# A change to a kernel

A Trainium2 kernel in raw Bass. Each change is traced through the code before it is run; then its result is given, and at the end why.

## The inputs

From the reference program:

~~~python
D_MODEL = 1024
BATCH = 1
SEQ = 1024
DEPTH = 1
N_BRANCHES = 4
BRANCH_WIDTH = D_MODEL // 4
RMS_EPS = 1e-6
CONV_WIDTH = 4
GLA_HEADS = 4
GLA_DV = BRANCH_WIDTH // GLA_HEADS
GLA_DK = GLA_DV // 2
GLA_RANK = 16
GLA_GATE_NORM = 16.0
GLA_CHUNK = 64
GLA_QK_W = GLA_HEADS * GLA_DK
GLA_V_W = GLA_HEADS * GLA_DV
LRU_WIDTH = BRANCH_WIDTH
LRU_BLOCKS = 4
LRU_C = 8.0
DIFF_HEADS = 4
DIFF_DV = BRANCH_WIDTH // DIFF_HEADS
DIFF_DH = DIFF_DV // 2
DIFF_QK_W = DIFF_HEADS * 2 * DIFF_DH
DIFF_V_W = DIFF_HEADS * DIFF_DV
Q_BLOCK = 128
GDN_HEADS = 4
GDN_DK = BRANCH_WIDTH // GDN_HEADS
GDN_DV = BRANCH_WIDTH // GDN_HEADS
GDN_CHUNK = 64
GDN_QK_W = GDN_HEADS * GDN_DK
GDN_V_W = GDN_HEADS * GDN_DV
IN_SPLITS = (GLA_QK_W, GLA_QK_W, GLA_V_W, GLA_V_W, 2 * GLA_RANK,
             LRU_WIDTH, LRU_WIDTH,
             DIFF_QK_W, DIFF_QK_W, DIFF_V_W,
             2 * GDN_QK_W + GDN_V_W, GDN_V_W, 4 * GDN_HEADS)
D_IN = sum(IN_SPLITS)
MEM_LEN = 256
XATTN_HEADS = 4
TOP_K = 2
~~~

The reference program's inputs, by name, type and shape:

~~~text
x: float32 [1, 1024, 1024]
mem: float32 [1, 256, 1024]
mix_norm: float32 [1, 1024]
w_in: float32 [1, 1024, 3120]
gla_lr_up: float32 [1, 2, 16, 128]
gla_lr_bias: float32 [1, 2, 128]
gla_norm: float32 [1, 64]
lru_conv_w: float32 [1, 4, 256]
lru_conv_b: float32 [1, 256]
lru_w_a: float32 [1, 2, 4, 64, 64]
lru_b_a: float32 [1, 2, 256]
lru_w_x: float32 [1, 2, 4, 64, 64]
lru_b_x: float32 [1, 2, 256]
lru_lambda: float32 [1, 2, 256]
diff_lq1: float32 [1, 32]
diff_lk1: float32 [1, 32]
diff_lq2: float32 [1, 32]
diff_lk2: float32 [1, 32]
diff_norm: float32 [1, 64]
gdn_conv_w: float32 [1, 4, 768]
gdn_a_log: float32 [1, 2, 4]
gdn_dt_bias: float32 [1, 2, 4]
gdn_norm: float32 [1, 64]
merge_w: float32 [1, 4, 1024, 1024]
merge_b: float32 [1, 4, 1024]
branch_up: float32 [1, 4, 256, 1024]
mix_out: float32 [1, 1024, 1024]
xattn_norm: float32 [1, 1024]
mem_norm: float32 [1, 1024]
xattn_wq: float32 [1, 1024, 1024]
xattn_wkv: float32 [1, 1024, 2048]
xattn_wo: float32 [1, 1024, 1024]
moe_norm: float32 [1, 1024]
moe_w_group: float32 [1, 1024, 4]
moe_b_group: float32 [1, 4]
moe_w_expert: float32 [1, 1024, 32]
moe_b_expert: float32 [1, 32]
moe_w1: float32 [1, 32, 1024, 512]
moe_w3: float32 [1, 32, 1024, 512]
moe_w2: float32 [1, 32, 512, 1024]
final_norm: float32 [1024]
~~~

## The kernel

This version passes the check below. Parts that the changes do not touch are left out, as marked.

~~~python
import math
from contextlib import ExitStack
import concourse.bass as bass
from concourse import mybir
P = 128
T = 1024
D = 1024
KT = D // P
TT = T // P
NH = 4
WS = 256.0
GSCALE = 1 / 16
# ... lines 13 to 26 left out
AX = mybir.AxisListType
# ... lines 28 to 49 left out
    def mark(self, *key):
        self.n += 1
        assert key not in self.found, (self.name, key)
        self.found[key] = self.n
        return self.sem, 1
    def at(self, *key):
        if self.known is None:
            return self.sem, 1
        return self.sem, self.known[self.name][key]
    def last(self):
        return self.sem, self.n
def plan_panels(A):
# ... lines 62 to 66 left out
        panels.append(dict(name=name, parts=parts, nk=nk, groups=groups))
# ... lines 68 to 74 left out
    def merge(i):
        mw = kview(A["merge_w"][i])
        up = kview(A["branch_up"][i])
# ... lines 78 to 110 left out
def plan_schedule(panels):
    order = []
    at = [0]
    index = {p["name"]: i for i, p in enumerate(panels)}
    def parts_of(kind):
        return 1 if kind[0] == "up" else 4
    def conv_all(i):
        order.extend(("conv", i, j) for j in range(panels[i]["nk"] // 2))
    def dense(*names, between=()):
        parts = []
        for n in names:
            i = index[n]
            assert i == at[0], (n, panels[at[0]]["name"])
            at[0] += 1
            groups = panels[i]["groups"]
            total = sum(parts_of(k) for k in groups)
            chunks = panels[i + 1]["nk"] // 2 if i + 1 < len(panels) else 0
            made = p = 0
            for g, kind in enumerate(groups):
                for part in range(parts_of(kind)):
                    steps = []
                    while made < chunks and made * total * 3 <= p * chunks * 4:
                        steps.append(("conv", i + 1, made))
                        made += 1
                    steps.append(("mm", i, g, part))
# ... lines 136 to 141 stand in the diff
            if step is not None:
                order.append(step)
            elif parts:
                order.extend(parts.pop(0))
        for steps in parts:
            order.extend(steps)
    def spread(steps, names):
        total = sum(parts_of(k) for n in names for k in panels[index[n]]["groups"])
        mixed, put = [], 0
        for j, step in enumerate(steps):
            mixed.append(step)
            while put < total * (j + 1) // len(steps):
                mixed.append(None)
                put += 1
        return mixed
    def norm(which, n):
        order.append(("norm_stats", which, n))
        for tt in range(n):
            order.append(("norm_tile", which, tt))
    merge = lambda i: [f"merge{i}{q}" for q in range(4)]
    norm("x", TT)
    conv_all(0)
    dense("lx", "lg")
    order.append(("lru_pre",))
# ... lines 166 to 169 left out
    for d in range(2):
        for name in ("pre", "sp", "scan", "exp", "mul", "kt"):
# ... lines 172 to 175 left out
    dense(*merge(1), between=gla)
    dense("gog", "dq", "dk", "dv", between=[None] * 16 + [("fin", "gla")] + [None] * 12 + [("fin_tr", "gla")])
# ... lines 178 to 182 left out
    dense(*merge(0), between=diff)
# ... lines 184 to 190 left out
        for part in range(9):
            gdn += [("gdn", i, part)] + [None] * (3, 1, 0, 1, 0, 0, 1, 0, 3)[part]
            if part == 3 and i + 1 < TT:
                gdn += [("gdn_kb", i + 1)]
# ... lines 195 to 215 stand in the diff
    schedule = plan_schedule(panels)
    counters = {}
# ... lines 218 to 225 left out
    with ExitStack() as ctx:
        def sem(name):
            return ctx.enter_context(nc.semaphore(name))
        def counter(name):
            if name not in counters:
                counters[name] = Counter(sem(name), name, known)
            return counters[name]
# ... lines 233 to 254 left out
        at = [0]
# ... lines 256 to 264 left out
        H = (f16(take(4096), KT, T), f16(take(4096), KT, T))
        H_OFF = at[0] - 8192
        MG_OFF = take(8192)
        merged = f32(MG_OFF, KT, T)
# ... lines 269 to 275 left out
        BR = take(0)
        BR_N = 52992 - BR
        X = f32(BR + 8192, TT, D)
        MP = (f16(BR, KT, T), f16(BR + 4096, KT, T))
        XH = [f32(BR + 16384 + 1024 * s, D) for s in range(2)]
        SQ = f32(BR + 18432, D)
        sc0 = small
        def scol(n):
            nonlocal sc0
            sc0 += n
            assert sc0 <= 3840
# ... lines 287 to 292 stand in the diff
        fin_r = scol(32)
        MEMT = (f16(MG_OFF, KT, 256), f16(MG_OFF + 1024, KT, 256))
        MEM = f32(MG_OFF + 2048, 2, D)
        XK = (f16(MG_OFF + 4096, KT, 256), f16(MG_OFF + 5120, KT, 256))
# ... lines 297 to 303 stand in the diff
        LXP = SB[:, o:o + 2056].rearrange("p (a b) -> p a b", b=1028)
        LU = f32(o + 2056, 2, T)
# ... lines 306 to 322 left out
        LRUP = scol(256)
        g_em, g_ee, g_eem, g_mid, g_end = (scol(TT) for _ in range(5))
# ... lines 325 to 462 left out
        pe_mm = counter("pe_mm")
# ... lines 464 to 471 left out
        g_of = {k: n for n, k in enumerate(kind_of)}
# ... lines 473 to 476 left out
        x_again = sem("x_again")
# ... lines 478 to 481 left out
        LAST_MM = len(kind_of) - 1
# ... lines 483 to 512 left out
        def make_hi(e, m, half):
            act = nc.scalar
            act.wait_ge(w_in[m][half], 16 * e + 16)
            if half == 0:
                after(act, pe_used[m], (1, 1, 2)[m] * e)
            nc.scalar.activation(half_of(XW[m][0], half), half_of(XLAND[m], half), ACT.Copy, scale=WS).then_inc(w_hi[m], 1)
        def make_lo(e, m, half):
            nc.vector.wait_ge(w_hi[m], 2 * e + half + 1)
            nc.vector.scalar_tensor_tensor(half_of(XW[m][1], half), half_of(XLAND[m], half), WS, half_of(XW[m][0], half),
                                           ALU.mult, ALU.subtract).then_inc(w_lo[m], 1)
# ... lines 523 to 529 left out
        def _(pe):
            for step in schedule:
                what = step[0]
                if what == "mm":
# ... lines 534 to 541 left out
                    if part == 0 and kind[0] == "mix" and g == 0:
                        pe.wait_ge(*counter("vec_pair").at("merged", KT - 1))
                    if part == 0 and kind[0] in ("wk", "wv") and g == 0:
                        pe.wait_ge(*counter("vec_norm").at("mem", "lo", 1))
                    if part == 0 and kind[0] == "wq" and g == 0:
                        pe.wait_ge(*counter("vec_norm").at("x1", "lo", TT - 1))
                    if part == 0 and kind[0] == "wo" and g == 0:
                        pe.wait_ge(*counter("vec_xattn").at("o", 2 * NH - 1))
                    if n == 0 and part == 0:
                        pe.wait_ge(*counter("vec_norm").at("x", "lo", TT - 1))
# ... lines 552 to 560 left out
                    if part == (0 if kind[0] == "up" else 3):
                        mm.then_inc(*pe_mm.mark(n))
                elif what == "norm_tile":
# ... lines 564 to 572 left out
                    elif which in ("x1", "x2"):
                        pe.wait_ge(*v.at("mem", "lo", 1))
# ... lines 575 to 580 left out
                elif what == "lru_dir":
                    d, t = step[1:]
                    q, a = counter("pe_lru"), counter("act_lru")
                    if d + t == 0:
                        pe.wait_ge(*counter("vec_lru").at("u", 1))
                        pe.wait_ge(par_in, 16 * N_PAR)
                        pe.wait_ge(*counter("vec_norm").at("x", "lo", TT - 1))
# ... lines 588 to 590 left out
                    for gate in range(2):
# ... lines 592 to 594 left out
                        mm.then_inc(*q.mark("gate", d, t, gate))
                elif what == "gla_pre":
                    d = step[1]
                    q, a, v = counter("pe_gla"), counter("act_gla"), counter("vec_gla")
                    pe.wait_ge(*counter("act_evac").at(g_of["glr", 0, 1]))
# ... lines 600 to 617 left out
                elif what == "gla_s":
# ... lines 619 to 622 left out
                    if i == 0:
                        pe.wait_ge(*v.at("qbd", d))
                        pe.wait_ge(*a.at("ktm", d, 1))
                        pe.wait_ge(*counter("act_evac").at(g_of["gv", 3]))
# ... lines 627 to 664 left out
                elif what == "diff_qk":
# ... lines 666 to 668 left out
                    if u == 0:
                        pe.wait_ge(*counter("act_evac").at(g_of["dv", 3]))
# ... lines 671 to 702 left out
                elif what == "gdn_ss":
                    s = step[1]
                    q, v, a = counter("pe_gdn"), counter("vec_gdnp"), counter("act_gdnp")
                    if s != "nv":
# ... lines 707 to 710 left out
                        for j in range(4):
                            nc.tensor.matmul(PS[:, 2 + j, :], bd64, NSQ[:, j // 2, (j % 2) * 512:(j % 2) * 512 + 512],
                                             start=True, stop=True).then_inc(*q.mark("ss", s, j))
                elif what == "gdn_tm":
# ... lines 715 to 717 left out
                    if s != "nq":
                        pe.wait_ge(*(v.at("norm", "nk") if s == "nk" else a.at("silu", "nv")))
# ... lines 720 to 735 left out
                elif what == "gdn":
                    i, part = step[1:]
                    q, v, a, po = (counter(f"{e}_gdn") for e in ("pe", "vec", "act", "pool"))
                    for d in range(2):
# ... lines 740 to 780 left out
                        else:
# ... lines 782 to 786 left out
                            mm.then_inc(*q.mark("wk", i, d))
                    for d in range(2):
# ... lines 789 to 802 left out
                        elif part == 8:
# ... lines 804 to 806 left out
                            pe.wait_ge(*a.at("wk", i, d))
# ... lines 808 to 815 left out
                    if part == 8:
                        for d in range(2):
# ... lines 818 to 826 left out
                            for h in range(NH):
                                mm = nc.tensor.matmul(PS[:, 2 + 3 * d, h * 64:h * 64 + 64], NQT[d][:, h, :],
# ... lines 829 to 840 stand in the diff
                        if g and j % 2 == 0:
                            for jj in range(2):
                                pe.wait_ge(*a.at("p", g - 1, j + jj))
                        for k in range(2):
                            for x, y in ((0, 0), (0, 1), (1, 0)):
                                mm = nc.tensor.matmul(PS[:, 2 + j // 2, (j % 2) * 256:(j % 2) * 256 + 256],
                                                      XQ[x][:, 2 * h + k, tt * P:tt * P + P], XK[y][:, 2 * h + k, :],
# ... lines 848 to 853 stand in the diff
                        pe.wait_ge(*v.at("pn", g, j // 2))
# ... lines 855 to 860 stand in the diff
                    for j in range(2):
                        for m in range(2):
# ... lines 863 to 867 left out
                elif what == "router":
# ... lines 869 to 873 left out
                    for b in range(2):
                        pe.wait_ge(*counter("act_norm").at("x2", "hi", tt, b))
                    for k in range(KT):
                        mm = nc.tensor.matmul(PS[:, 6, 36 * tt:36 * tt + 36], H3[:, k, tt * P:tt * P + P], WR[:, k, :],
                                              start=k == 0, stop=k == KT - 1)
# ... lines 879 to 884 left out
            nc.tensor.matmul(PS[:, 6, 0:NE], ones, r_at, start=True, stop=True).then_inc(*q.mark("count"))
# ... lines 886 to 907 left out
            def up(e, s, n):
# ... lines 909 to 925 left out
            def period(e, s, n):
                up(e, s, n)
# ... lines 928 to 932 left out
            def block_beyond(e, j):
                x_tr(e, 0, j + NE // 2)
                up(e, 0, j + NE // 2)
# ... lines 936 to 941 left out
        def _(sp):
            for step in schedule:
                if step[0] == "conv":
# ... lines 945 to 947 left out
                    if c >= NLAND:
                        sp.wait_ge(*vec_lo.at(c - NLAND))
                    for src, k0, c0 in panels[i]["parts"]:
# ... lines 951 to 958 stand in the diff
                        for half in range(2):
                            sp.dma_start(half_of(XLAND[m], half), half_of(WSRC[m][:, 0], half)).then_inc(w_in[m][half], 16)
                elif step[0] == "norm_tile" and step[1] == "x2":
                    tt = step[2]
                    sp.wait_ge(*counter("vec_norm").at("x2", "xh", tt))
                    sp.dma_start(XH_D[tt * P:tt * P + P, :], XH[tt % 2]).then_inc(xhat_out[tt % 2], 16)
            sp.wait_ge(*counter("vec_norm").at("x2", "xh", TT - 1))
            sp.dma_start(gain_row, A["gains"][4].partition_broadcast(P)).then_inc(gain_in, 16)
            def load(e, m, done):
                for half in range(2):
                    sp.wait_ge(w_lo[m], 2 * done - 1 + half)
                    sp.dma_start(half_of(XLAND[m], half).unsqueeze(1), WSRC[m][:, bass.ds(e, 1), half * (KT, KT, KE)[m] // 2:(half + 1) * (KT, KT, KE)[m] // 2])\
# ... lines 971 to 977 left out
            def load_beyond(e, j):
                expert = sp.value_load(OVI[0:1, bass.ds(j, 1)], min_val=0, max_val=NE - 1)
# ... lines 980 to 982 left out
            sp.wait_ge(*counter("vec_route").at("gates"))
            beyond(sp, load_beyond)
            for tt in range(TT):
                sp.wait_ge(*counter("vec_final").at("out", tt))
                sp.dma_start(out[tt * P:tt * P + P, :], XH_OUT[tt]).then_inc(out_done, 16)
            sp.wait_ge(out_done, 16 * TT)
# ... lines 989 to 995 left out
        def _(act):
# ... lines 997 to 1001 left out
            for step in schedule:
                what = step[0]
                if what == "conv":
# ... lines 1005 to 1007 left out
                    if j == 0 and i >= 2:
                        act.wait_ge(*pe_mm.at(last_group[i - 2]))
# ... lines 1010 to 1012 left out
                elif what == "evac":
                    i, g = step[1:]
                    n = gid[i, g]
                    kind = kind_of[n]
# ... lines 1017 to 1023 stand in the diff
                        if n == g_of["gate", 1, 0, 0]:
                            act.wait_ge(par_in, 16 * N_PAR)
# ... lines 1026 to 1028 left out
                    elif name in ("wk", "wv", "wq"):
                        if name == "wk" and g == 0:
                            act.wait_ge(*counter("vec_pair").at("merged", KT - 1))
                        if n == g_of["wq", 0, 0]:
                            act.wait_ge(*pe_mm.at(g_of["mix", 3, 3]))
                        if name == "wq":
                            dst = XQ[0][:, kind[1], kind[2] * 512:kind[2] * 512 + 512]
                            src = bank
                        else:
                            src = bank.rearrange("p (a b) -> p a b", a=2)
# ... lines 1039 to 1045 stand in the diff
                        elif name == "nba":
                            dst, src = NBA_, bank[:, 0:P]
                        elif name == "glr":
# ... lines 1049 to 1075 left out
                elif what == "norm_stats":
                    which, n = step[1:]
                    a = counter("act_norm")
                    if which == "x":
                        S.dma_start(gain_row, A["gains"][0].partition_broadcast(P)).then_inc(gain_in, 16)
                        for tt in range(TT):
                            S.dma_start(X[:, tt, :], A["x"][tt * P:tt * P + P, :]).then_inc(x_in[tt], 16)
                        src = X
                    elif which == "mem":
                        act.wait_ge(*counter("vec_pair").at("merged", KT - 1))
                        act.wait_ge(*counter("pool_merge").at(g_of["up", 3, KT - 1, 1]))
                        act.wait_ge(*counter("vec_evac").at(g_of["up", 3, KT - 1, 1]))
                        S.dma_start(gain_row, A["gains"][1].partition_broadcast(P)).then_inc(gain_in, 16)
                        S.dma_start(MEM[:, 0, :], A["mem"][0:P, :]).then_inc(x_in[0], 16)
                        S.dma_start(MEM[:, 1, :], A["mem"][P:2 * P, :]).then_inc(x_in[1], 16)
                        src = MEM
                    else:
# ... lines 1093 to 1109 stand in the diff
                    S.activation(norm_r[:, 0:n], norm_r[:, 0:n], ACT.Exp, scale=-0.5).then_inc(*a.mark(which, "r"))
                elif what == "norm_tile":
                    which, tt = step[1:]
                    dst = {"x": H, "mem": MEMT, "x1": H2, "x2": (H3,)}[which]
                    a = counter("act_norm")
                    act.wait_ge(*counter("pe_norm").at(which, "tr", tt))
                    if which == "mem" and tt == 0:
                        act.wait_ge(*counter("vec_pair").at("merged", KT - 1))
                    for b in range(2):
# ... lines 1119 to 1126 stand in the diff
                    act.wait_ge(*counter("vec_lru").at("nabs"))
                    S.activation(l_e, l_t, ACT.Exp).then_inc(*a.mark("e"))
                elif what == "lru_dir":
# ... lines 1130 to 1132 left out
                    act.wait_ge(*q.at("gate", d, t, 0))
                    if k:
                        dp, tp = divmod(k - 1, 2)
# ... lines 1136 to 1139 left out
                    act.wait_ge(*q.at("gate", d, t, 1))
# ... lines 1141 to 1148 left out
                elif what == "lru_fin":
                    a, v = counter("act_lru"), counter("vec_lru")
                    act.wait_ge(*counter("act_evac").at(g_of["lg", 1, 1]))
# ... lines 1152 to 1186 left out
                elif what == "fin":
# ... lines 1188 to 1199 left out
                    S.activation(f["tmp"], f["o"], ACT.Square).then_inc(*a.mark("sq", br))
                    if f["gate"] is not None:
                        act.wait_ge(*counter("act_evac").at(g_of[{"gla": "gog", "gdn": "nz"}[br], 3]))
                        S.activation(f["gate"], f["gate"], ACT.Silu).then_inc(*a.mark("silu", br))
                    act.wait_ge(*v.at("ss", br))
# ... lines 1205 to 1207 left out
                elif what == "fin_tr":
# ... lines 1209 to 1211 left out
                    if br != "gla":
                        act.wait_ge(*pe_mm.at(g_of["up", {"diff": 1, "gdn": 0}[br], KT - 1, 1]))
# ... lines 1214 to 1248 left out
                elif what == "gdn_silu":
# ... lines 1250 to 1254 left out
                    if s != "nv":
                        act.wait_ge(*a.last())
                        if s == "nk":
                            act.wait_ge(*v.at("norm", "nq"))
                        S.activation(NSQ, dst, ACT.Square).then_inc(*a.mark("sq", s))
                elif what == "gdn_ss":
                    s = step[1]
                    a, v, q = counter("act_gdnp"), counter("vec_gdnp"), counter("pe_gdn")
                    if s != "nv":
                        for j in range(4):
                            act.wait_ge(*q.at("ss", s, j))
                            if j == 0:
                                act.wait_ge(*q.at("ss", s, 3))
# ... lines 1268 to 1279 left out
                elif what == "gdn_scal":
                    a, v = counter("act_gdnp"), counter("vec_gdnp")
                    ba = NBA_.rearrange("p (c k d h) -> p k d c h", c=TT, k=2, d=2)
                    act.wait_ge(*counter("act_evac").at(g_of["nba", 0]))
# ... lines 1284 to 1292 left out
                elif what == "gdn":
                    i, part = step[1:]
                    a, v, q = (counter(f"{e}_gdn") for e in ("act", "vec", "pe"))
                    for d in range(2):
# ... lines 1297 to 1305 left out
                        elif part == 8:
                            act.wait_ge(*q.at("wk", i, d))
                            S.activation(NWK[d], PS[:, 2 + 3 * d, 0:256].rearrange("p (t n) -> p t n", t=2), ACT.Copy, scale=-1.0)\
                                .then_inc(*a.mark("wk", i, d))
                    if part == 8 and i < 4:
                        for d in range(2):
# ... lines 1312 to 1327 stand in the diff
                        act.wait_ge(*v.at("mx", g, j // 2))
                        if j == 0 and g >= 2:
                            act.wait_ge(*q.at("t", g - 2))
# ... lines 1331 to 1341 stand in the diff
                        S.activation(XO[0][:, 2 * h + j, half * 512:half * 512 + 512], PS[:, 6 + j, :], ACT.Copy)\
                            .then_inc(*a.mark("o", g, j))
# ... lines 1344 to 1394 left out
            for tt in range(TT):
                act.wait_ge(*v.at("sum", tt))
                S.activation(YG[1][:, tt, :], X[:, tt, :], ACT.Square, accum_out=f_ss[:, tt:tt + 1]).then_inc(*a.mark("sq", tt))
# ... lines 1398 to 1402 left out
        def _(dve):
# ... lines 1404 to 1423 left out
            for step in schedule:
# ... lines 1425 to 1433 left out
                elif what == "evac":
# ... lines 1435 to 1440 left out
                    if name == "up":
                        first = kind[1] == 1
# ... lines 1443 to 1445 left out
                        dve.wait_ge(*pe_mm.at(n))
                        if not first:
                            dst = SG[2 + o % 2]
                            if n >= 4 and kind_of[n - 4][0] == "up" and kind_of[n - 4][1] != 1:
                                dve.wait_ge(*counter("pool_merge").at(n - 4))
                            elif o >= 34 and n >= 4 and kind_of[n - 4][0] != "up":
                                prev = [m for m in range(n) if kind_of[m][0] == "up"][-2]
                                dve.wait_ge(*counter("pool_merge").at(prev))
                        V.scalar_tensor_tensor(dst, bank, 1 / WS, SG[o % 2], ALU.mult, ALU.mult).then_inc(*e.mark(n))
                    elif name in ("mix", "wo"):
                        dve.wait_ge(*pe_mm.at(n))
                        if n == g_of["mix", 0, 0]:
                            dve.wait_ge(x_again, 16 * TT)
                        xs = X[:, 2 * kind[2]:2 * kind[2] + 2, kind[1] * 256:kind[1] * 256 + 256]
                        V.scalar_tensor_tensor(xs, bank.rearrange("p (a b) -> p a b", a=2), 1 / WS, xs, ALU.mult, ALU.add)\
                            .then_inc(*e.mark(n))
                    elif name in ("wk", "wv", "wq"):
                        dve.wait_ge(*counter("act_evac").at(n))
                        if name == "wq":
                            hi, lo = (XQ[s][:, kind[1], kind[2] * 512:kind[2] * 512 + 512] for s in range(2))
                            src = bank
                        else:
                            q = kind[1]
                            src = bank.rearrange("p (a b) -> p a b", a=2)
# ... lines 1470 to 1475 stand in the diff
                    src = MEM if which == "mem" else X
                    dst = {"x": H, "mem": MEMT, "x1": H2, "x2": None}[which]
# ... lines 1478 to 1480 left out
                    if tt >= 2:
                        dve.wait_ge(*counter("pe_norm").at(which, "tr", tt - 2))
                        if which == "x2":
# ... lines 1484 to 1486 left out
                    for b in range(0 if which == "x2" else 2):
                        dve.wait_ge(*a.at(which, "hi", tt, b))
                        ts = slice(tt * P, tt * P + P)
                        V.tensor_tensor(dst[1][:, 4 * b:4 * b + 4, ts],
# ... lines 1491 to 1498 stand in the diff
                    lam = cols[:, C_LAM:C_LAM + 4]
                    V.tensor_scalar(l_q, lam, -1.0, None, ALU.mult).then_inc(*v.mark("neg"))
# ... lines 1501 to 1506 left out
                    V.tensor_tensor(l_s, l_s, l_q, ALU.add).then_inc(*v.mark("sp"))
# ... lines 1508 to 1510 left out
                    dve.wait_ge(*counter("act_evac").at(g_of["lx", 1, 1]))
# ... lines 1512 to 1553 left out
                elif what == "gla_scan":
# ... lines 1555 to 1558 left out
                    V.scalar_tensor_tensor(TA, TA, 0.0, TB, ALU.max, ALU.add).then_inc(*v.mark("sp", d))
# ... lines 1560 to 1621 left out
                elif what == "fin":
# ... lines 1623 to 1627 left out
                    V.tensor_reduce(fin_ss, t3, AX.X, ALU.add).then_inc(*v.mark("ss", br))
# ... lines 1629 to 1632 left out
                    if f["scale"] != 1.0:
                        V.scalar_tensor_tensor(o3, o3, f["scale"], bc(gain.unsqueeze(1), P, 32, 64), ALU.mult, ALU.mult)\
                            .then_inc(*v.mark("g" if f["gate"] is not None else "done", br))
                    else:
                        V.tensor_tensor(o3, o3, bc(gain.unsqueeze(1), P, 32, 64), ALU.mult).then_inc(*v.mark("g", br))
                    if f["gate"] is not None:
                        dve.wait_ge(*a.at("silu", br))
                        dve.wait_ge(*v.last())
                        V.tensor_tensor(f["o"], f["o"], f["gate"], ALU.mult).then_inc(*v.mark("done", br))
# ... lines 1642 to 1650 left out
                elif what == "diff_pre":
# ... lines 1652 to 1656 left out
                    V.tensor_reduce(d_lam[:, 0:2], dots, AX.X, ALU.add).then_inc(*v.mark("dots"))
# ... lines 1658 to 1703 left out
                    V.tensor_copy(DAT[u % 2][:, 4:8, :], PS[:, 6, :].rearrange("p (k n) -> p k n", k=4)).then_inc(*v.mark("at", u, 1))
                elif what == "gdn_conv":
# ... lines 1706 to 1709 left out
                    dve.wait_ge(*counter("act_evac").at(g_of[s, 1, 1]))
                    if s != "nv":
                        dve.wait_ge(*counter("pool_gdnp").at(*(("pad",) if s == "nq" else ("pad", 1))))
                    if s == "nv":
                        dve.wait_ge(*v.at("norm", "nk"))
# ... lines 1715 to 1721 left out
                elif what == "gdn_norm":
# ... lines 1723 to 1725 left out
                    if s != "nv":
                        dve.wait_ge(*a.at("rn", s))
                        V.tensor_tensor(dst, dst, NSQ, ALU.mult).then_inc(*v.mark("norm", s))
                elif what == "gdn_scal":
# ... lines 1730 to 1734 left out
                    dve.wait_ge(*counter("act_evac").at(g_of["nba", 0]))
# ... lines 1736 to 1743 left out
                    V.scalar_tensor_tensor(n_t[0], n_t[0], 0.0, n_la, ALU.max, ALU.add).then_inc(*v.mark("sp"))
# ... lines 1745 to 1757 left out
                elif what == "gdn":
# ... lines 1759 to 1795 left out
                    if part == 8:
                        for d in range(2):
# ... lines 1798 to 1804 left out
                                    .then_inc(*v.mark(*(("state", i, d) if t else ("state0", i, d))))
                            if i >= 4:
# ... lines 1807 to 1818 stand in the diff
                        if g >= 2 and j == 0:
                            dve.wait_ge(*a.at("p", g - 2, 3))
                        V.tensor_reduce(x_mx[g % 2][:, 2 * j:2 * j + 2], PS[:, 2 + j, :].rearrange("p (a b) -> p a b", a=2), AX.X, ALU.max)\
                            .then_inc(*v.mark("mx0", g, j))
# ... lines 1823 to 1838 stand in the diff
                        V.tensor_tensor(XO[1][:, 2 * h + j, hs], PS[:, 6 + j, :], XO[0][:, 2 * h + j, hs], ALU.subtract)\
                            .then_inc(*v.mark(*(("o", g) if j else ("o0", g))))
            v, a, q = counter("vec_route"), counter("act_route"), counter("pe_route")
# ... lines 1842 to 1847 left out
            def first(dst, diff, w, n, key):
                then(V.tensor_scalar(w, diff, 0.0, None, ALU.is_ge), key, "is_max")
                then(V.tensor_tensor(w, w, bc(K_DESC[:, 32 - n:32].unsqueeze(1), P, TT, n), ALU.mult), key, "weighted")
                then(V.tensor_reduce(r_wm, w, AX.X, ALU.max), key, "first")
# ... lines 1852 to 1858 left out
            then(V.tensor_reduce(r_gm, r_l[:, :, 0:NG], AX.X, ALU.max), "group_max")
# ... lines 1860 to 1881 left out
            dve.wait_ge(*q.at("count"))
            then(V.tensor_copy(r_cnt, PS[:, 6, 0:NE]), "count")
# ... lines 1884 to 1978 left out
        def _(pool):
# ... lines 1980 to 2018 left out
            for step in schedule:
                what = step[0]
                if what == "evac":
# ... lines 2022 to 2024 left out
                    if kind[0] == "up" and kind[1] != 1:
                        dst = merged[:, kind[2], kind[3] * 512:kind[3] * 512 + 512]
                        pool.wait_ge(*counter("vec_evac").at(n))
                        G.tensor_tensor(dst, dst, SG[2 + (gate_no[n] - 1) % 2], ALU.add).then_inc(*counter("pool_merge").mark(n))
# ... lines 2029 to 2051 left out
                elif what == "diff_qk":
# ... lines 2053 to 2055 left out
                    if u == 0:
                        pool.wait_ge(*counter("act_evac").at(g_of["dq", 1, 1]))
                    if u >= 2:
                        pool.wait_ge(*counter("pe_diff").at("s", u - 2, 1))
                    if counter("pool_merge").n:
                        pool.wait_ge(*counter("pool_merge").last())
# ... lines 2062 to 2081 left out
                elif what == "gdn_kb":
                    i = step[1]
                    po, q = counter("pool_gdn"), counter("pe_gdn")
                    for d in range(2):
# ... lines 2086 to 2091 left out
                        for t in range(2):
                            for u in range(2):
                                if po.n:
                                    pool.wait_ge(*po.last())
                                if counter("pool_merge").n:
                                    pool.wait_ge(*counter("pool_merge").last())
# ... lines 2098 to 2140 left out
                elif what == "norm_stats" and step[1] == "x2":
                    po = counter("pool_route")
                    pool.wait_ge(*counter("pool_merge").at(g_of["up", 3, KT - 1, 1]))
                    pool.wait_ge(*pe_mm.at(LAST_MM))
# ... lines 2145 to 2186 left out
        for gate, name in enumerate(("lru_w_a", "lru_w_x")):
# ... lines 2188 to 2196 left out
def kernel(**inputs):
# ... lines 2198 to 2207 left out
    def program(known):
        nc = _bacc.Bacc("TRN2", target_bir_lowering=False, num_devices=1)
        A = {n[3:-5]: nc.dram_tensor(n, v.shape, mybir.dt.from_np(v.dtype), kind="ExternalInput").ap()
             for n, v in arrays.items()}
        out = nc.dram_tensor("out_0_dram", (1, T, D), F32, kind="ExternalOutput").ap()
        A["xhat"] = nc.dram_tensor("xhat", (T, D), F32, kind="Internal").ap()
        A["yrows"] = nc.dram_tensor("yrows", (NBLK * P, D), F32, kind="Internal").ap()
# ... lines 2215 to 2218 left out
~~~

## The check

Each version is built for the chip and then run in the instruction-level simulator with its race detector on. The run must end, and the outputs must be finite and agree with the reference within bounds. A version can fail by a data race, a semaphore race, a deadlock, NaN or inf, wrong values, a read of memory that it has not written, or a refusal by the build. The simulator fills memory that was never written with NaN and refuses most reads of bytes that still belong to an earlier tile.

## Change 1, to the kernel above

~~~diff
--- before.py
+++ after.py
@@ -136,6 +136,8 @@
                     p += 1
                     if part == parts_of(kind) - 1:
                         steps.append(("evac", i, g))
+                    if kind == ("gate", 3, kind[-2], 0) and kind[-2] and part == 2:
+                        steps.append(("merged_pair", kind[-2] - 1))
                     parts.append(steps)
             parts[-1].extend(("conv", i + 1, j) for j in range(made, chunks))
         for step in between:
@@ -195,21 +197,33 @@
     dense("nq", "nk", "nv", *merge(2), between=gdn)
     dense("nz")
     order.extend([("fin", "gdn"), ("fin_tr", "gdn")])
+    order.append(("x_again",))
     dense(*merge(3))
-    order.append(("merged_pair",))
-    dense(*[f"mix{q}" for q in range(4)])
-    norm("mem", 2)
-    dense(*[f"wk{q}" for q in range(4)], *[f"wv{q}" for q in range(4)])
-    norm("x1", TT)
-    dense(*[f"wq{q}" for q in range(4)])
-    order.extend(("xattn", g) for g in range(2 * NH))
-    dense(*[f"wo{q}" for q in range(4)])
+    order.append(("merged_pair", KT - 1))
+    late = [None] * 3 + [("norm_stats", "mem", 2)] + [None] * 5 + [("norm_tile", "mem", 0)] + [None] * 4 + [("norm_tile", "mem", 1)]
+    late += [None] * (64 - late.count(None)) + [("norm_stats", "x1", TT)] + [None] * 6
+    for tt in range(TT):
+        late += [("norm_tile", "x1", tt)] + [None] * 3
+    late += [None] * (64 + 32 + 18 - late.count(None))
+    last = 2 * NH - 1
+    for g in range(last + 1):
+        late += [("xattn_s", g), None, None, ("xattn_n", g), None] + [("xattn_o", g - 1)] * (g > 0) + [None, ("xattn_t", g), None, None]
+    late += [("xattn_o", last)]
+    dense(*[f"mix{q}" for q in range(4)], *[f"wk{q}" for q in range(4)], *[f"wv{q}" for q in range(4)],
+          *[f"wq{q}" for q in range(4)], between=late)
+    order.append(("experts_first",))
+    first = [None] * 8
+    for m in range(2):
+        for half in range(2):
+            first += [("first_pair", m, half)] + [None] * 12
+    dense(*[f"wo{q}" for q in range(4)], between=first)
     order.append(("norm_stats", "x2", TT))
     for tt in range(TT):
         order.append(("norm_tile", "x2", tt))
         if tt:
             order.append(("router", tt - 1))
     order.append(("router", TT - 1))
+    order.extend(("first_pair", 2, half) for half in range(2))
     return order
 def build(nc, A, out, known):
     panels = plan_panels(A)
@@ -287,6 +301,7 @@
             return f32(sc0 - n, n)
         norm_ss = scol(8)
         norm_r = scol(8)
+        norm_sq = scol(4 * TT).rearrange("p (t q) -> p t q", q=4)
         eps_col = scol(1)
         lneighth = scol(1)
         fin_ss = scol(32)
@@ -297,7 +312,7 @@
         XV = (f16(MG_OFF + 6144, 2, D), f16(MG_OFF + 7168, 2, D))
         H2 = H
         XQ = MP
-        XO = H
+        XO = XQ
         XP = [f32(YP_OFF + 1024 * s, 4, 256) for s in range(2)]
         XPT = [(f16(YP_OFF + 2048 + 1024 * s, 2, 512), f16(YP_OFF + 2560 + 1024 * s, 2, 512)) for s in range(2)]
         o = BR
@@ -829,12 +844,12 @@
                                                       NVN[d].rearrange("p t n -> p (t n)")[:, h * 64:h * 64 + 64],
                                                       start=False, stop=h == NH - 1)
                             mm.then_inc(*q.mark("o", i, d))
-                elif what == "xattn":
+                elif what == "xattn_s":
                     g = step[1]
                     h, half = divmod(g, 2)
                     q, v, a = (counter(f"{e}_xattn") for e in ("pe", "vec", "act"))
+                    pe.wait_ge(*counter("vec_evac").at(g_of["wq", 2 * h + 1, half]))
                     if g == 0:
-                        pe.wait_ge(*counter("vec_evac").at(g_of["wq", 7, 1]))
                         pe.wait_ge(*counter("vec_norm").at("x1", "lo", TT - 1))
                     for j in range(4):
                         tt = 4 * half + j
@@ -848,6 +863,9 @@
                                                       start=(k == 0 and x + y == 0), stop=(k == 1 and x == 1))
                         if j % 2:
                             mm.then_inc(*q.mark("s", g, j // 2))
+                elif what == "xattn_t":
+                    g = step[1]
+                    q, v, a = (counter(f"{e}_xattn") for e in ("pe", "vec", "act"))
                     if g:
                         pe.wait_ge(*v.at("pt", g - 1, 1))
                     for j in range(4):
@@ -855,6 +873,10 @@
                         for m in range(2):
                             tr = nc.tensor.transpose(PS[:, 4 + m, j * P:j * P + P], XP[g % 2][:, j, m * P:m * P + P], ident)
                     tr.then_inc(*q.mark("t", g))
+                elif what == "xattn_o":
+                    g = step[1]
+                    h, half = divmod(g, 2)
+                    q, v, a = (counter(f"{e}_xattn") for e in ("pe", "vec", "act"))
                     pe.wait_ge(*v.at("pt", g, 1))
                     if g:
                         pe.wait_ge(*v.at("o", g - 1))
@@ -951,8 +973,8 @@
                         if k0 <= k < k0 + src.shape[1]:
                             sp.dma_start(LAND[c % NLAND][:, :, c0:c0 + src.shape[2]], src[:, k - k0:k - k0 + 2, :])\
                                 .then_inc(land[c % NLAND], 16)
-                elif step[0] == "norm_stats" and step[1] == "x2":
-                    sp.wait_ge(*pe_mm.at(LAST_MM))
+                elif step[0] == "experts_first":
+                    sp.wait_ge(*pe_mm.at(g_of["wq", 7, 1]))
                     sp.wait_ge(*counter("pool_merge").at(g_of["up", 3, KT - 1, 1]))
                     sp.dma_start(WR, A["router_w"].rearrange("(k p) n -> p k n", p=P)).then_inc(wr_in, 16)
                     for m in range(3):
@@ -1017,7 +1039,8 @@
                     name = kind[0]
                     bank = PS[:, n % 2, :]
                     e = counter("act_evac")
-                    act.wait_ge(*pe_mm.at(n))
+                    if name != "wo":
+                        act.wait_ge(*pe_mm.at(n))
                     if name == "gate":
                         if n >= 4 and kind_of[n - 4][0] == "gate":
                             act.wait_ge(*counter("vec_evac").at(n - 3))
@@ -1039,7 +1062,16 @@
                             q = kind[1]
                             dst = XK[0][:, 2 * q:2 * q + 2, :] if name == "wk" else XV[0][:, :, q * 256:q * 256 + 256]
                         S.activation(dst, src, ACT.Copy, scale=1 / WS).then_inc(*e.mark(n))
-                    elif name not in ("up", "mix", "wo"):
+                    elif name == "wo":
+                        c = counter("act_sq")
+                        act.wait_ge(*counter("vec_evac").at(n))
+                        for s in range(2):
+                            if c.n:
+                                act.wait_ge(*c.last())
+                            tt = 2 * kind[2] + s
+                            S.activation(SQ[:, 0:256], X[:, tt, kind[1] * 256:kind[1] * 256 + 256], ACT.Square,
+                                         accum_out=norm_sq[:, tt, kind[1]:kind[1] + 1]).then_inc(*c.mark(kind[1], tt))
+                    elif name not in ("up", "mix"):
                         if name in ("gv", "gog", "dv", "nz"):
                             dst = {"gv": GVT, "gog": GOGT, "dv": DVT, "nz": NZT}[name][:, 2 * kind[1]:2 * kind[1] + 2, :]
                             src = bank.rearrange("p (a b) -> p a b", a=2)
@@ -1093,17 +1125,17 @@
                         act.wait_ge(*counter("vec_norm").at(*(("mem", "xh", 1) if which == "x1" else ("x1", "xh", TT - 1))))
                         S.dma_start(gain_row, A["gains"][GAINS.index(which)].partition_broadcast(P)).then_inc(gain_in, 16)
                         src = X
-                    for tt in range(n):
+                    for tt in range(0 if which == "x2" else n):
                         if which == "x":
                             act.wait_ge(x_in[tt], 16)
                         elif which == "mem":
                             act.wait_ge(x_in[tt], 32)
                         elif tt == 0:
-                            act.wait_ge(*counter("vec_evac").at(g_of["mix" if which == "x1" else "wo", 3, 3]))
+                            act.wait_ge(*counter("vec_evac").at(g_of["mix", 3, 3]))
                         if tt or which != "x":
                             act.wait_ge(*a.last())
                         S.activation(SQ, src[:, tt, :], ACT.Square, accum_out=norm_ss[:, tt:tt + 1]).then_inc(*a.mark(which, "sq", tt))
-                    act.wait_ge(*a.last())
+                    act.wait_ge(*(counter("vec_norm").at("x2", "ss") if which == "x2" else a.last()))
                     act.wait_ge(*counter("pool_const").at("cols"))
                     S.activation(norm_r[:, 0:n], norm_ss[:, 0:n], ACT.Ln, scale=1 / D, bias=eps_col).then_inc(*a.mark(which, "ln"))
                     act.wait_ge(*a.last())
@@ -1119,8 +1151,6 @@
                         S.activation(dst[0][:, 4 * b:4 * b + 4, tt * P:tt * P + P],
                                      PS[:, 2 + 2 * (tt % 2) + b, :].rearrange("p (k n) -> p k n", k=4), ACT.Copy)\
                             .then_inc(*a.mark(which, "hi", tt, b))
-                    if which == "x2" and tt >= 2:
-                        make_hi(0, *divmod(tt - 2, 2))
                 elif what == "lru_pre":
                     a, v = counter("act_lru"), counter("vec_lru")
                     act.wait_ge(par_in, 16 * N_PAR)
@@ -1312,16 +1342,23 @@
                             c = i if d == 0 else TT - 1 - i
                             act.wait_ge(*q.at("o", i, d))
                             S.activation(NO[:, c, :], PS[:, 2 + 3 * d, 0:256], ACT.Copy).then_inc(*a.mark("o", i, d))
-                elif what == "merged_pair":
-                    a = counter("act_pair")
+                elif what == "x_again":
                     act.wait_ge(*counter("pe_fin").at("tr", "gdn", 1))
                     act.wait_ge(*counter("vec_fin").at("y", 3))
                     for tt in range(TT):
                         S.dma_start(X[:, tt, :], A["x"][tt * P:tt * P + P, :]).then_inc(x_again, 16)
-                    act.wait_ge(*counter("pool_merge").at(g_of["up", 3, KT - 1, 1]))
-                    for k in range(KT):
+                elif what == "merged_pair":
+                    a = counter("act_pair")
+                    for k in [step[1]]:
+                        act.wait_ge(*counter("pool_merge").at(g_of["up", 3, k, 1]))
                         S.activation(MP[0][:, k, :], merged[:, k, :], ACT.Copy).then_inc(*a.mark("merged", k))
-                elif what == "xattn":
+                elif what == "first_pair":
+                    if step[1:] == (0, 0):
+                        act.wait_ge(*counter("pe_xattn").at("o", 2 * NH - 1, 1))
+                    elif step[1:] == (2, 0):
+                        act.wait_ge(*pe_mm.at(LAST_MM))
+                    make_hi(0, *step[1:])
+                elif what == "xattn_s":
                     g = step[1]
                     a, v, q = (counter(f"{e}_xattn") for e in ("act", "vec", "pe"))
                     for j in range(4):
@@ -1331,11 +1368,17 @@
                         S.activation(XP[g % 2][:, j, :], PS[:, 2 + j // 2, (j % 2) * 256:(j % 2) * 256 + 256], ACT.Exp,
                                      scale=1 / 16, bias=x_mx[g % 2][:, j:j + 1], accum_out=x_l[g % 2][:, j:j + 1])\
                             .then_inc(*a.mark("p", g, j))
+                elif what == "xattn_t":
+                    g = step[1]
+                    a, v, q = (counter(f"{e}_xattn") for e in ("act", "vec", "pe"))
                     for m in range(2):
                         act.wait_ge(*q.at("t", g))
                         if g >= 2 and m == 0:
                             act.wait_ge(*q.at("o", g - 2, 1))
                         S.activation(XPT[g % 2][0][:, m, :], PS[:, 4 + m, :], ACT.Copy).then_inc(*a.mark("pt", g, m))
+                elif what == "xattn_o":
+                    g = step[1]
+                    a, v, q = (counter(f"{e}_xattn") for e in ("act", "vec", "pe"))
                     h, half = divmod(g, 2)
                     for j in range(2):
                         act.wait_ge(*q.at("o", g, j))
@@ -1470,6 +1513,9 @@
                             hi, lo = ((XK[s][:, 2 * q:2 * q + 2, :] if name == "wk" else XV[s][:, :, q * 256:q * 256 + 256])
                                       for s in range(2))
                         V.scalar_tensor_tensor(lo, src, 1 / WS, hi, ALU.mult, ALU.subtract).then_inc(*e.mark(n))
+                elif what == "norm_stats" and step[1] == "x2":
+                    dve.wait_ge(*counter("act_sq").at(3, TT - 1))
+                    V.tensor_reduce(norm_ss, norm_sq, AX.X, ALU.add).then_inc(*counter("vec_norm").mark("x2", "ss"))
                 elif what == "norm_tile":
                     which, tt = step[1:]
                     v, a = counter("vec_norm"), counter("act_norm")
@@ -1491,8 +1537,6 @@
                                         PS[:, 2 + 2 * (tt % 2) + b, :].rearrange("p (k n) -> p k n", k=4),
                                         dst[0][:, 4 * b:4 * b + 4, ts], ALU.subtract)\
                             .then_inc(*v.mark(*((which, "lo", tt) if b else (which, "lo0", tt))))
-                    if which == "x2" and tt >= 2:
-                        make_lo(0, *divmod(tt - 2, 2))
                 elif what == "lru_pre":
                     v = counter("vec_lru")
                     dve.wait_ge(par_in, 16 * N_PAR)
@@ -1807,12 +1851,13 @@
                                 V.tensor_tensor(NO[:, c, :], PS[:, 2 + 3 * d, 0:256], NO[:, c, :], ALU.add).then_inc(*v.mark("o", i, d))
                 elif what == "merged_pair":
                     v, a = counter("vec_pair"), counter("act_pair")
-                    for k in range(KT):
+                    for k in [step[1]]:
                         dve.wait_ge(*a.at("merged", k))
                         V.tensor_tensor(MP[1][:, k, :], merged[:, k, :], MP[0][:, k, :], ALU.subtract).then_inc(*v.mark("merged", k))
-                elif what == "xattn":
+                elif what == "first_pair":
+                    make_lo(0, *step[1:])
+                elif what == "xattn_s":
                     g = step[1]
-                    h, half = divmod(g, 2)
                     v, a, q = (counter(f"{e}_xattn") for e in ("vec", "act", "pe"))
                     for j in range(2):
                         dve.wait_ge(*q.at("s", g, j))
@@ -1823,16 +1868,26 @@
                         dve.wait_ge(*v.last())
                         V.tensor_scalar(x_mx[g % 2][:, 2 * j:2 * j + 2], x_mx[g % 2][:, 2 * j:2 * j + 2], -1 / 16, None, ALU.mult)\
                             .then_inc(*v.mark("mx", g, j))
+                elif what == "xattn_n":
+                    g = step[1]
+                    v, a, q = (counter(f"{e}_xattn") for e in ("vec", "act", "pe"))
                     for j in range(2):
                         dve.wait_ge(*a.at("p", g, 2 * j + 1))
                         V.reciprocal(x_l[g % 2][:, 2 * j:2 * j + 2], x_l[g % 2][:, 2 * j:2 * j + 2]).then_inc(*v.mark("rl", g, j))
                         dve.wait_ge(*v.last())
                         V.tensor_tensor(XP[g % 2][:, 2 * j:2 * j + 2, :], XP[g % 2][:, 2 * j:2 * j + 2, :],
                                         bc(x_l[g % 2][:, 2 * j:2 * j + 2].unsqueeze(2), P, 2, 256), ALU.mult).then_inc(*v.mark("pn", g, j))
+                elif what == "xattn_t":
+                    g = step[1]
+                    v, a, q = (counter(f"{e}_xattn") for e in ("vec", "act", "pe"))
                     for m in range(2):
                         dve.wait_ge(*a.at("pt", g, m))
                         V.tensor_tensor(XPT[g % 2][1][:, m, :], PS[:, 4 + m, :], XPT[g % 2][0][:, m, :], ALU.subtract)\
                             .then_inc(*v.mark("pt", g, m))
+                elif what == "xattn_o":
+                    g = step[1]
+                    h, half = divmod(g, 2)
+                    v, a, q = (counter(f"{e}_xattn") for e in ("vec", "act", "pe"))
                     for j in range(2):
                         dve.wait_ge(*a.at("o", g, j))
                         hs = slice(half * 512, half * 512 + 512)
~~~

### Trace

1. Hunks in order.
   - `dense` adds `("merged_pair", k-1)` steps at part 2 of `gate 3,k,0`.
   - The tail of the schedule moves `x_again` before merge 3. It interleaves mem norm, x1 norm and split attention steps in `late` over mix/wk/wv/wq, and `first_pair` over wo.
   - `norm_sq` is a new 32-column small buffer.
   - `XO = XQ` (it was H).
   - PE: xattn is split into `_s` (banks 2,3), `_t` (banks 4,5) and `_o` (banks 6,7). The wait becomes `vec_evac` of `wq, 2h+1, half`.
   - SP: the experts' loads wait for `wq 7,1`.
   - ACT: wo squares into SQ/`norm_sq` under `act_sq`; the x2 stats change; `x_again`, `merged_pair`, `first_pair` and the split xattn follow.
   - DVE: x2 sum over `norm_sq`; per-k pair; `make_lo` in `first_pair`; split xattn.

2. `merged_pair`. The condition compares the whole tuple with `("gate", 3, kind[-2], 0)`. Only k = 1..7 match, giving pairs 0..6, and `("merged_pair", KT - 1)` adds 7. ACT waits `pool_merge` at `up 3,k,1`, writes MP[0][:,k], and DVE waits `act_pair` before writing MP[1][:,k]. All eight marks exist once. PE's first mix waits `("merged", KT - 1)`, and DVE writes the pairs in order. Whether the `up` group stands before the step is decided by the left-out `merge` panels, so that remains open.

3. `x_again`. X is at BR+8192..16384 and MP at BR..8192, so the loads do not meet the pair writes. The loads keep both waits, `pe_fin` tr and `vec_fin` y, and DVE still waits `x_again, 16 * TT`, the full sum of eight loads. The full total needs every load, so it is exact.

4. Sizes of `between`. A `None` pops one entry of `parts`; each entry is one part of one group. `parts_of` is 4 except for up.
   - mix: `kind[1]` is 0..3 and `kind[2]` is 0..3, so 16 groups, 64 parts.
   - wk, wv: one 256-column group per panel (`q = kind[1]`, bank viewed as 2 by 256), so 8 groups, 32 parts. This agrees with the constant `64 + 32`.
   - wq: `kind[1]` 0..7, `kind[2]` 0..1 (512 columns), so 16 groups, 64 parts.
   - The total is 160 parts.

5. Norms in `late`. The mem stats come at part 3, the mem tiles at parts 8 and 12; wk begins at 64 and waits `mem lo 1`, already scheduled. x1 stats come at part 64, after every mix evac step. x1 tiles run at 70, 73, ..., 91, ahead of wq at 96 with its wait on `x1 lo TT-1`. The ACT wait on `vec_evac` at `mix 3,3` therefore has its producer earlier. No cycle here.

6. XO over XQ. `_s` for g reads XQ[:, 2h+k, tt*P] with tt in 4*half..4*half+3, which is columns half*512..+512. `_o` writes XO[:, 2h+j] over the same columns. ACT waits `q.at("o", g, j)`, and PE issues s(g) before o(g); the Trainium skill says MATMULs start and complete in program order. XO[1] follows XO[0] through `a.at("o", g, j)`. Another head uses other k rows. The alias is sound, provided s(g) sees a finished XQ.

7. Does s(g) get its XQ? The PE now runs `pe.wait_ge(*counter("vec_evac").at(g_of["wq", 2 * h + 1, half]))` in its own program order. The `Nones` are filled to 64+32+18 = 114 before `("xattn_s", 0)`. Each g then adds 2 + 1 + 1 + 2 = 6. So s(g) stands after part 114+6g, that is after 18+6g wq parts.
   - g=0: 18 parts; group (1,0) is in the first panel, whose 16 parts are done. Satisfied.
   - g=1: 24 parts; (1,1) is done by 16. Satisfied.
   - g=2: 30 parts; with column tile outer, (3,0) ends at 28; with half outer, at 24. Satisfied.
   - g=3: 36 parts; (3,1) ends at 32. Satisfied.
   - g=4: 42 parts; the third panel holds 32..48. With column tile outer, (5,0) takes parts 40..43 and ends at 44, after s(4). With half outer it ends at 40.
   - g=5: 48 parts; (5,1) ends at 48. Satisfied.
   - g=6: 54 parts; the fourth panel is 48..64. (7,0) ends at 60 or 56 in the two orders. Both are later than 54.
   - g=7: 60 parts; (7,1) ends at 64.

8. Can the order of groups inside a panel, which is left out, rescue this? Four wq panels of 256 columns each hold two of the eight column tiles, so panel 3 holds tiles 6 and 7 in both halves. By 54 parts just one panel-3 group is complete, and by 60 three. s(6) needs (7,0) and s(7) needs (7,1): both orders of step 7 miss (7,0). An exotic order starting with (7,0) would also need (7,1) among the first three, while the SP hunk uses `g_of["wq", 7, 1]` as the last wq group. With that one last, s(7) is at 60 and its group ends at 64. The shortfall holds.

9. Does the wait really close a cycle? The DVE evac of wq runs `dve.wait_ge(*counter("act_evac").at(n))`. ACT's evac waits `pe_mm.at(n)`, and `pe_mm` is marked only on `part == 3` of the group. That matmul stands after s(g) in the PE's stream. `Counter.at` takes the value from `known`, so it is the full count for that group; `vec_evac` marks come in DVE order, and none of the later ones can stand in, because their evac steps also come later. The PE sits at the wait, its last part is never issued, ACT and DVE wait behind it. Nothing else increments `vec_evac`.

10. Could spare `Nones` shift this? The total is 114 + 48 = 162 against 160 parts; the surplus is met only by `elif parts` after s(7). Nothing precedes s(4) that pops more than one part per `None`, and conv steps ride inside the parts. The position stands.

11. Remaining places. `norm_sq` is written by 32 squares with distinct `[tt, q]` cells, each waiting `vec_evac` of its wo group; the sum waits `act_sq.at(3, TT - 1)`, the last mark. SQ is serialised by `c.last()`. ACT no longer waits `pe_mm` for wo, but `vec_evac` implies it. `first_pair` (0,0) sits after attention o(7) in program order; (2,0) waits `LAST_MM`. x_l: `_n` takes the reciprocal after `p` at 2j+1, and XP is normalised before `_t`. PSUM banks 0,1 for mm, 2,3 for s, 4,5 for t and 6,7 for o stay apart. None of this is reached before the stop.

12. Weighing. The cycle of steps 7 to 9 is static: the PE waits at s(4) (tile-outer order) or at s(6) for an evacuation of a group whose final matmul it has yet to issue. It holds for every timing. An earlier race in the merge 3 interleave of step 2 is only possible, through lines left out. The forecast is a hang in the attention interleaved with wq.

Verdict before the run: it deadlocks (chance of passing: 4 in 100).

### Result

The version deadlocked.

~~~text
DeadlockException: Deadlock detected!
simulate(): machine quiescent with 11 timeline(s) still parked — deadlock:
  Core 0: DVE waits for PE, PE waits for DVE.
  The program has branches, so an instruction said to be still to come may never run.
  Core 0: DVE is stuck at I-17281 (EventSemaphore, just before kernel.py:1866): pe_xattn (Sem186) is 18 and must be >= 19. PE I-9306 (Matmult, kernel.py:861) would add 1, but comes 12 instructions after I-9294, where PE is stuck; 21 more instructions would add to it.
  Core 0: PE is stuck at I-9294 (EventSemaphore, just before kernel.py:861): vec_evac (Sem171) is 98 and must be >= 99. DVE I-17290 (TensorScalarPtr, kernel.py:1515) would add 1, but comes 5 instructions after I-17281, where DVE is stuck; 21 more instructions would add to it.
  Core 0: ACT is stuck at I-13808 (EventSemaphore, just before kernel.py:1368): vec_xattn (Sem187) is 46 and must be >= 48. DVE I-17282 (TensorReduce, kernel.py:1866) would add 1, but comes 1 instruction after I-17281, where DVE is stuck; 49 more 
~~~

## Trying a fix

Step 7's tile-outer case: pe_xattn 18 stops short of s(4), and vec_evac 99 is wq (5,0), 64+16+8+11. It ends at part 44; s(4) stands at 42. s(6) and s(7) slip likewise. Starting at 24 instead of 18 covers all.

~~~diff
--- before.py
+++ after.py
@@ -205,5 +205,5 @@
     for tt in range(TT):
         late += [("norm_tile", "x1", tt)] + [None] * 3
-    late += [None] * (64 + 32 + 18 - late.count(None))
+    late += [None] * (64 + 32 + 24 - late.count(None))
     last = 2 * NH - 1
     for g in range(last + 1):
~~~

s(g) now follows min(64, 24+6g) wq parts: 24, 30, 36, 42, 48, 54, 60, 64, against needs of 12, 16, 28, 32, 44, 48, 60, 64. Surplus None entries pop nothing once the parts are gone. Buffer waits keep their order. The remaining risk is a fault after attention, in the early expert loads, first_pair or the squares, whose memory placement is left out; that seems modest. Chance of passing: 84 in 100.

The patched version passed the check.

The pass confirms that the later start puts each s(g) behind its wq evacuation and that the early expert loads, `first_pair` and squares pass the check with it; nothing was run on a chip. It cures the order and leaves the wait alone. It gives up six parts of overlap: s(6) has no slack and s(7) follows all of wq. Placing each `xattn_s` after its own group's end would also meet these waits.

## Why change 1 failed

Each engine runs its steps of `schedule` in order, so a wait can never be met if the chain of work that feeds it needs an instruction that the waiting engine has only later in its own stream. Here the PE waits at s(4), after 42 wq parts, for the evacuation of wq (5,0), whose last matmul is its own part 44. Before the change all wq panels ran before any `xattn`. A chip would be harmed: the Trainium skill's page on debugging hangs lists an unsatisfiable set of semaphore waits as a cause of hangs.

The trace in hindsight. The forecast was right. Steps 7 and 9 decided it, and both hold. One side remark is false: step 11 ends with "None of this is reached before the stop", but it had listed the `x_l`, XP and PSUM bank uses of the attention steps, and `pe_xattn` at 18 shows that those ran through t(3). The wo, x2 and `first_pair` parts lie beyond the stop. The forecast does not rest on that remark. Steps 7 and 12 left the order inside a panel open; the count of 99 that the PE needs at s(4) settles it as half within column tile, since (5,0) would be the tenth wq group, count 98, in the other order. Step 2 rested on the left-out `merge` panels. The merge 3 race that step 12 calls only possible did not show: the run of the patched version reported none. Step 8 inferred from the SP wait that ("wq", 7, 1) is the last group; the needed count of 99 for (5,0) fits that.

To carry over. When consumer steps are interleaved into a producer's stream by counted fillers, compute for every consumer index the parts released before it and compare with the end of the group its wait names. A schedule that is safe for g=0 to 3 can fall short at g=4 when the fillers release fewer parts per index (6 here) than the named groups need on average (8 here, 16 per head).
